# Pooling mixer, mLSTM and two gated feed-forward layers with RMS normalisation

A Trainium2 kernel in raw Bass, and a series of changes to it. Each change is traced through the code, then its result is given.

Weights stream as 171 numbered tiles: the SP queue loads each into one of two `wraw` slots, ScalarE writes its high part to `whi`, VectorE its low part to `wlo`, and TensorE multiplies into PSUM banks that VectorE empties. The residual lives in `h0` and later `h1`; ScalarE and VectorE build high and low parts of the scaled input, with sums of squares collected in `acc` for the norms. The mLSTM runs 4 heads of 8 chunks in hardware loops over `h`, with GpSimd staging `qkv` slices, TensorE making scores and state updates, and pairs of buffers alternating by chunk parity. Finally, the result is transposed, scaled per token into the two slots of `out_rows`, and stored by SP. All ordering between engines is by explicit semaphore counts, many seeded with `SEED` so that the first chunks pass their reuse waits.

## The inputs

The reference program's inputs, by name, type and shape:

~~~text
x: float32 [1, 1024, 1024]
pool_norm: float32 [1, 1024]
pool_w: float32 [1, 4, 256, 256]
pool_scale: float32 [1, 1024]
mlstm_norm: float32 [1, 1024]
mlstm_w_in: float32 [1, 1024, 3080]
mlstm_gate_bias: float32 [1, 8]
mlstm_head_norm: float32 [1, 1024]
mlstm_w_out: float32 [1, 1024, 1024]
ffn_norm: float32 [2, 1024]
ffn_w_in: float32 [2, 1024, 5632]
ffn_w_out: float32 [2, 2816, 1024]
final_norm: float32 [1024]
~~~

## The kernel

This version passes the check below. Parts that the changes do not touch are left out, as marked.

~~~python
from types import SimpleNamespace
import concourse.bass as bass
from concourse import mybir
from concourse.alu_op_type import AluOpType as ALU
F32 = mybir.dt.float32
F32R = mybir.dt.float32r
ACT = mybir.ActivationFunctionType
P = 128
D = 1024
NT = 1024
HALF = 512
KD = D // P
D_FF = 2816
NJ = D_FF // P
FFN_BLOCKS = [(0, 8), (8, 7), (15, 7)]
HEADS = 4
DQK = 128
DV = 256
QSCALE = DQK ** -0.5
CH = 128
NCH = NT // CH
EPS = 1e-6
NEG = -3.0e38
GROUPS = 4
PADT = 16
T_POOL = 0
T_FFN0 = 2
N_FFN = 2 * NJ + 3 * KD
T_GATE = T_FFN0 + N_FFN
T_QKV = T_GATE + 1
T_O = T_QKV + 16
T_OUT = T_O + 8
T_FFN1 = T_OUT + 8
T_END = T_FFN1 + N_FFN
G_POOL, G_SCALE, G_MLSTM, G_HEAD, G_FFN0, G_FFN1, G_FINAL = range(7)
def unit(n, half):
    return 2 * n + 12 + half
SEED = 4
GATE_STEPS = 12
def made(i):
    return i + (SEED + 1)
def freed(i):
    return i + (SEED - 1)
def build(nc, x, pool_norm, pool_w, pool_scale, mlstm_norm, mlstm_w_in, mlstm_gate_bias, mlstm_head_norm,
          mlstm_w_out, ffn_norm, ffn_w_in, ffn_w_out, final_norm, out):
    h_spill = nc.dram_tensor("h_spill", [P, KD, NT], F32, kind="Internal").ap()
    rows_dram = nc.dram_tensor("rows_dram", [HEADS, 2, NT], F32, kind="Internal").ap()
    base = (nc.sbuf_base + 31) // 32 * 32
    arena_bytes = 212 * 1024 - 4096 - 1024
    nc.alloc_sbuf_tensor("arena", [P, arena_bytes // 4], F32)
    cursor = [base]
    def at(name, shape, dt, offset=None):
        size = 4
        for s in shape[1:]:
            size *= s
        if offset is None:
            offset = cursor[0]
            cursor[0] += (size + 31) // 32 * 32
            assert cursor[0] <= base + arena_bytes, (name, cursor[0] - base)
        return nc.alloc_sbuf_tensor_at(name, shape, dt, offset=offset)
# ... lines 61 to 80 left out
    R = at("R", [P, NT], F32)
# ... lines 82 to 107 left out
    def core(name, shape):
        t = at(name, shape, F32, cursor_core[0])
        size = 4
        for s in shape[1:]:
            size *= s
        cursor_core[0] += (size + 31) // 32 * 32
        assert cursor_core[0] <= base + arena_bytes
        return t
    bc = core("bc", [P, 4, 2, CH])
    stage = core("stage", [P, 2, 4, CH])
    kwv = core("kwv", [P, 2, CH + DV + 1])
    dmat = core("dmat", [P, 2, CH])
    smat = core("smat", [P, 2, CH])
    qs = core("qs", [P, 2, CH])
    state = core("state", [P, DV + 1])
    hn = core("hn", [P, 2, DV])
    yt = core("yt", [P, 2, 2, CH])
    tiny = core("tiny", [P, 2, 8])
    minus_half = core("minus_half", [P, 1])
    bank = [nc.alloc_psum_tensor(f"bank{i}", [P, HALF], F32) for i in range(8)]
    names = """
    x_loaded gains_loaded bias_loaded gate_i_loaded raw_even raw_odd w_hi w_ready unit_done unit_read
    consts gains_t gains_ready xt_done xt_read sq_done acc_done acc_zeroed stat_done var_ready sd_ready rstd_ready
    pooled pool_chain pool_hi pool_ready x_hi x_ready
    silu_done silu_scaled act_hi a_ready
    spilled h_back rows_out gate_chain gate_act rows_final cols_done cols_ready o_sig o_ready
    staged tr_done kv_ready bc0 bc1 bc2 bc3 z_ready d_ready st_done s_ready qs_ready num_done cupd_done c_updated
    c_zeroed den_ready inv_ready ssq_ready var_c rs_ready tot_ready hn_ready ht_done y_ready y_hi y_lo core_consts
    waits_passed fin_scaled var_tok sd_tok rstd_tok_ready ft_done ft_read_v ft_read_a out_even out_odd
    """.split()
    s = SimpleNamespace(**{n: nc.alloc_semaphore(n) for n in names})
    raw_loaded = [s.raw_even, s.raw_odd]
    out_stored = [s.out_even, s.out_odd]
    bc_loaded = [s.bc0, s.bc1, s.bc2, s.bc3]
    halves = [slice(0, HALF), slice(HALF, NT)]
    def blk3(ap):
        return ap.rearrange("p (a n) -> p a n", a=1)
    def one(t, c, cols_):
        return t[:, bass.ds(c, 1), cols_]
    w_in_view = [ffn_w_in[l].rearrange("(k p) m -> p k m", p=P) for l in range(2)]
    w_out_view = [ffn_w_out[l].rearrange("(k p) m -> p k m", p=P) for l in range(2)]
    w_mix = mlstm_w_in[0].rearrange("(k p) m -> p k m", p=P)
    w_mix_out = mlstm_w_out[0].rearrange("(k p) m -> p k m", p=P)
    ffn_stages = []
    for l, n in ((0, T_FFN0), (1, T_FFN1)):
        for b, (j0, nb) in enumerate(FFN_BLOCKS):
            ffn_stages.append((l, n, j0, nb, b == 0, b == len(FFN_BLOCKS) - 1))
            n += 2 * nb + KD
# ... lines 156 to 159 left out
    def _(sp):
        for t in range(KD):
            sp.dma_start(x_tok[:, t, :], x[0, t * P:(t + 1) * P, :]).then_inc(s.x_loaded, 16)
        for r, g in enumerate([pool_norm[0], pool_scale[0], mlstm_norm[0], mlstm_head_norm[0], ffn_norm[0],
                               ffn_norm[1], final_norm]):
            sp.dma_start(gain_rows[r * KD:(r + 1) * KD, :], g.rearrange("(k p) -> k p", p=P)) \
              .then_inc(s.gains_loaded, 16)
        with nc.allow_non_contiguous_dma(reason="eight biases, one per partition"):
            for bias, h in ((bias_i, 0), (bias_f, HEADS)):
                sp.dma_start(bias[0:HEADS, :], mlstm_gate_bias[0, h:h + HEADS].rearrange("(h a) -> h a", a=1)) \
                  .then_inc(s.bias_loaded, 16)
        for t in range(2):
            sp.dma_start(wraw[:, t, :, :].rearrange("p (a b) m -> p a (b m)", b=2),
                         pool_w[0, 2 * t:2 * t + 2].rearrange("g (k p) m -> p (g k) m", p=P)) \
              .then_inc(raw_loaded[t], 16)
        def load(n, par, src, nb=KD):
            sp.wait_ge(s.w_ready, n - 1)
            sp.dma_start(wraw[:, par, 0:nb, :], src).then_inc(raw_loaded[par], 16)
        def ffn_loads(stage):
            l, n0, j0, nb, _, _ = stage
            with sp.Fori(0, nb) as j:
                for part in range(2):
                    load(n0 + part + 2 * j, (n0 + part) % 2,
                         w_in_view[l][:, :, bass.ds(j * P + (part * D_FF + j0 * P), P)])
            with sp.Fori(0, KD // 2) as c:
                for part in range(2):
                    load(n0 + 2 * nb + part + 2 * c, (n0 + part) % 2,
                         w_out_view[l][:, j0:j0 + nb, bass.ds(c * (2 * P) + part * P, P)], nb)
        for st in ffn_stages[:3]:
            ffn_loads(st)
        sp.wait_ge(s.w_ready, T_GATE - 1)
        gate_cols = 2 * HEADS * DQK + 2 * HEADS * DV
        sp.dma_start(wraw[:, T_GATE % 2, :, 0:HEADS], w_mix[:, :, gate_cols:gate_cols + HEADS]) \
          .then_inc(s.gate_i_loaded, 16)
        sp.wait_ge(s.gate_i_loaded, 16)
        sp.dma_start(wraw[:, T_GATE % 2, :, 32:32 + HEADS], w_mix[:, :, gate_cols + HEADS:gate_cols + 2 * HEADS]) \
          .then_inc(raw_loaded[T_GATE % 2], 16)
        def mix_loads(n0, c0, count):
            with sp.Fori(0, count // 2) as c:
                for part in range(2):
                    load(n0 + part + 2 * c, (n0 + part) % 2,
                         w_mix[:, :, bass.ds(c * (2 * P) + (c0 + part) * P, P)])
        sp.wait_ge(s.unit_read, unit(T_GATE - 1, 1) + 1)
        sp.dma_start(h_spill, h0[:, :, :]).then_inc(s.spilled, 16)
        mix_loads(T_QKV, 0, 16)
        sp.wait_ge(s.rows_final, 3)
        sp.dma_start(rows_dram, ri[0:HEADS, :, :]).then_inc(s.rows_out, 16)
        mix_loads(T_O, 16, 8)
        for part in range(2):
            load(T_OUT + part, (T_OUT + part) % 2, w_mix_out[:, :, part * P:(part + 1) * P]) if part == 0 else None
        sp.wait_ge(s.rows_out, 16)
        sp.wait_ge(s.o_ready, 16)
        sp.wait_ge(s.core_consts, 3)
        with sp.Fori(0, HEADS) as h:
            for c in range(NCH):
                sp.wait_ge(s.c_updated, h * NCH + (c + 1))
                sp.dma_start(bc[:, c % 4, :, :],
                             rows_dram[bass.ds(h, 1), :, c * CH:(c + 1) * CH].to_broadcast([P, 2, CH])) \
                  .then_inc(bc_loaded[c % 4], 16)
        sp.wait_ge(s.staged, 2 * SEED + 2 * HEADS * NCH)
        sp.wait_ge(s.spilled, 16)
        sp.dma_start(h1[:, :, :], h_spill).then_inc(s.h_back, 16)
        load(T_OUT + 1, (T_OUT + 1) % 2, w_mix_out[:, :, P:2 * P])
        with sp.Fori(1, KD // 2) as c:
            for part in range(2):
                load(T_OUT + part + 2 * c, (T_OUT + part) % 2,
                     w_mix_out[:, :, bass.ds(c * (2 * P) + part * P, P)])
        for st in ffn_stages[3:]:
            ffn_loads(st)
        for t in range(KD):
            sp.wait_ge(s.ft_read_v, t + 1)
            sp.wait_ge(s.ft_read_a, t + 1)
            sp.dma_start(out[0, t * P:(t + 1) * P, :], out_rows[:, t % 2, :]).then_inc(out_stored[t % 2], 16)
        for par in range(2):
            sp.wait_ge(out_stored[par], 16 * KD // 2)
    @blk.gpsimd
    def _(pool):
        g = nc.gpsimd
        for sem in (s.tr_done, s.z_ready, s.d_ready, s.st_done, s.s_ready, s.qs_ready, s.num_done,
                    s.cupd_done, s.c_updated, s.hn_ready, s.ht_done, s.y_ready, s.y_hi):
            pool.sem_inc(sem, SEED)
        pool.sem_inc(s.kv_ready, 2 * SEED)
        pool.sem_inc(s.staged, 2 * SEED)
        g.memset(ident[:, :], 0.0).then_inc(s.consts, 1)
        g.memset(ones[:, :], 1.0).then_inc(s.consts, 1)
        g.memset(causal[:, :], 0.0).then_inc(s.consts, 1)
        pool.wait_ge(s.consts, 3)
        g.affine_select(out=ident[:, :], in_=ident[:, :], compare_op=ALU.not_equal, fill=1.0, base=0,
                        pattern=[[-1, P]], channel_multiplier=1).then_inc(s.consts, 1)
        g.affine_select(out=causal[:, :], in_=causal[:, :], compare_op=ALU.is_ge, fill=NEG, base=0,
                        pattern=[[1, P]], channel_multiplier=-1).then_inc(s.consts, 1)
        for t in range(PADT):
            g.memset(inv_count[:, t:t + 1], 1.0 / (t + 1)).then_inc(s.consts, 1)
        pool.wait_ge(s.o_ready, 16)
        g.memset(minus_half[:, :], -0.5).then_inc(s.core_consts, 1)
        for p in range(2):
            g.memset(kwv[:, p, CH + DV:CH + DV + 1], 1.0).then_inc(s.core_consts, 1)
        def stage_chunk(h, c):
            i = h * NCH + c
            pool.wait_ge(s.st_done, freed(i))
            pool.wait_ge(s.qs_ready, freed(i))
            tok = slice(c * CH, (c + 1) * CH)
            g.tensor_copy(stage[:, c % 2, 0:1, :], qkv[:, bass.ds(h, 1), tok])
            g.tensor_copy(stage[:, c % 2, 1:2, :], qkv[:, bass.ds(h + HEADS, 1), tok]).then_inc(s.staged, 1)
            g.tensor_copy(stage[:, c % 2, 2:4, :], qkv[:, bass.ds(h * 2 + 2 * HEADS, 2), tok]).then_inc(s.staged, 1)
        pool.wait_ge(s.core_consts, 3)
        with pool.Fori(0, HEADS) as h:
            stage_chunk(h, 0)
            for c in range(NCH):
                if c + 1 < NCH:
                    stage_chunk(h, c + 1)
                pool.wait_ge(s.var_c, h * NCH + (c + 1))
                g.tensor_tensor(tiny[:, c % 2, 4:5], tiny[:, c % 2, 3:4], minus_half[:, :], ALU.pow) \
                 .then_inc(s.rs_ready, 1)
    @blk.tensor
    def _(pe):
        mmul = nc.tensor.matmul
        pe.wait_ge(s.consts, 5)
        pe.wait_ge(s.x_loaded, 16 * KD)
        for c in range(KD):
            for half in range(2):
                k = 2 * c + half
                if k >= 4:
                    pe.wait_ge(s.xt_read, k - 3)
                for t in range(4):
                    last = nc.tensor.transpose(bank[4 + k % 4][:, t * P:(t + 1) * P],
                                               x_tok[:, 4 * half + t, c * P:(c + 1) * P], ident[:, :])
                last.then_inc(s.xt_done, 1)
        pe.wait_ge(s.gains_loaded, 16 * 7)
        nc.tensor.transpose(bank[0][:, 0:56], gain_rows[0:56, :], ident[0:56, 0:56]).then_inc(s.gains_t, 1)
        def stats(index):
            for half in range(2):
                pe.wait_ge(s.acc_done, 2 * KD * (index + 1) - 1 + half)
                mmul(bank[4 + half][:, :], ones[:, :], acc[:, halves[half]], start=True, stop=True) \
                    .then_inc(s.stat_done, 1)
# ... lines 295 to 329 left out
        def pairs(n0, start, end, *args, **kw):
            with pe.Fori(start, end) as i:
                for part in range(2):
                    tile_products(2 * i + (n0 + part), (n0 + part) % 2, *args, **kw)
        def x_blocks(index):
            return lambda k, half: pe.wait_ge(s.x_ready, 2 * (KD * index + k) + half + 1)
        def ffn(stage, x_index):
            l, n0, j0, nb, first, _ = stage
            if first:
                tile_products(n0, n0 % 2, x_hi_of[l], x_lo_of[l], ready=x_blocks(x_index),
                              after_half=lambda half: stats(x_index + 1) if half == 0 else None)
                tile_products(n0 + 1, (n0 + 1) % 2, x_hi_of[l], x_lo_of[l])
            pairs(n0, int(first), nb, x_hi_of[l], x_lo_of[l])
            j_all = l * NJ + j0
            pairs(n0 + 2 * nb, 0, KD // 2, a_hi[l], a_lo[l], nb,
                  ready=lambda k, half: pe.wait_ge(s.a_ready, 2 * (j_all + k) + half + 1))
# ... lines 346 to 358 left out
        def scores(h, c):
            i, p = h * NCH + c, c % 2
            pe.wait_ge(s.staged, i * 2 + (2 * SEED + 2))
            pe.wait_ge(s.kv_ready, i * 2 + (2 * SEED - 2))
            for b in range(3):
                last = nc.tensor.transpose(bank[4 + p][:, b * CH:(b + 1) * CH], stage[:, p, 1 + b, :], ident[:, :])
            last.then_inc(s.tr_done, 1)
            pe.wait_ge(s.s_ready, freed(i))
            mmul(bank[6 + p][:, 0:CH], stage[:, p, 1, :], stage[:, p, 0, :], start=True, stop=True) \
                .then_inc(s.st_done, 1)
# ... lines 369 to 381 left out
        def h_transposed(h, c):
            i, p = h * NCH + c, c % 2
            pe.wait_ge(s.hn_ready, made(i))
            pe.wait_ge(s.y_ready, i + SEED)
            for b in range(2):
                last = nc.tensor.transpose(bank[3][:, b * CH:(b + 1) * CH], hn[:, p, b * CH:(b + 1) * CH],
                                           ident[:, :])
            last.then_inc(s.ht_done, 1)
        pe.wait_ge(s.unit_read, unit(T_O + 7, 1) + 1)
        pe.wait_ge(s.cols_ready, 1)
        with pe.Fori(0, HEADS) as h:
            scores(h, 0)
# ... lines 394 to 399 left out
            h_transposed(h, NCH - 1)
        pe.wait_ge(s.y_ready, SEED + HEADS * NCH)
        pe.wait_ge(s.c_updated, SEED + HEADS * NCH)
        pairs(T_OUT, 0, 4, xhi, xlo,
              ready=lambda k, half: pe.wait_ge(s.y_lo, (k // 2) * NCH + 4 * half + 4))
        for st in ffn_stages[3:]:
            ffn(st, 2)
        pe.wait_ge(s.acc_done, 2 * KD * 5)
        for t in range(KD):
            last = mmul(bank[4][:, t:t + 1], acc[:, t * P:(t + 1) * P], ones[:, 0:1], start=True, stop=True)
        last.then_inc(s.stat_done, 1)
        pe.wait_ge(s.fin_scaled, 2 * KD)
        pe.wait_ge(s.unit_read, unit(T_END - 1, 1) + 1)
        for t in range(KD):
            for part in range(2):
                k = 2 * t + part
                if t >= 2:
                    pe.wait_ge((s.ft_read_v, s.ft_read_a)[part], t - 1)
                for b in range(4):
                    last = nc.tensor.transpose(bank[k % 4][:, b * P:(b + 1) * P],
                                               x_fin[:, 4 * part + b, t * P:(t + 1) * P], ident[:, :])
                last.then_inc(s.ft_done, 1)
    @blk.scalar
    def _(act):
        fn = nc.scalar.activation
        def plain_wait():
            act.sem_inc(s.waits_passed, 1)
        def split_hi(n, par):
            act.wait_ge(raw_loaded[par], n * 8 + (16 - 8 * par))
            act.wait_ge(s.unit_done, n * 2 + (unit(0, 1) - 3))
            fn(whi[par][:, :, :], wraw[:, par, :, :], ACT.Copy).then_inc(s.w_hi, 1)
        def square(h, c, half, k):
            if not isinstance(k, int) or k >= 2:
                act.wait_ge(s.acc_done, k - 1)
            plain_wait()
            fn(blk3(sq[:, half, :]), one(h, c, halves[half]), ACT.Square).then_inc(s.sq_done, 1)
        def root(index):
            for half in range(2):
                act.wait_ge(s.var_ready, 2 * index + half + 1)
                fn(R[:, halves[half]], R[:, halves[half]], ACT.Sqrt).then_inc(s.sd_ready, 1)
        def high_of_x(h, c, half, gain_row, last=False, layer=0):
            plain_wait()
            fn(one(x_fin if last else x_hi_of[layer], c, halves[half]), one(h, c, halves[half]), ACT.Copy,
               scale=gain[:, gain_row, bass.ds(c, 1)]).then_inc(s.fin_scaled if last else s.x_hi, 1)
        for t in range(2):
            act.wait_ge(raw_loaded[t], 16)
            fn(whi[t][:, :, :], wraw[:, t, :, :], ACT.Copy).then_inc(s.w_hi, 1)
        for c in range(KD):
            for half in range(2):
                act.wait_ge(s.xt_read, 2 * c + half + 1)
                square(h0, c, half, 2 * c + half)
        root(0)
        act.wait_ge(s.gains_ready, 1)
        for c in range(KD):
            for half in range(2):
                act.wait_ge(s.pooled, 2 * c + half + 1)
                src = (pool_a, pool_b)[(c // 2) % 2]
                fn(a_hi[0][:, c, halves[half]], src[:, PADT + half * HALF:PADT + (half + 1) * HALF], ACT.Copy) \
                    .then_inc(s.pool_hi, 1)
        for c in range(KD):
            for half in range(2):
                act.wait_ge(s.unit_read, 2 * c + half + 1)
                high_of_x(h0, c, half, G_FFN0)
                square(h0, c, half, 2 * KD + 2 * c + half)
        split_hi(T_FFN0, 0)
        def ffn_in_pair(stage, j, stat_index=None):
            l, n0 = stage[:2]
            n, par = j * 2 + n0, n0 % 2
            jj = (j + (l * NJ + stage[2])) * 2
            split_hi(n + 1, 1 - par)
            if stat_index is not None:
                root(stat_index)
            for half in range(2):
                act.wait_ge(s.unit_read, n * 2 + (unit(0, half) + 1))
                fn(gate_buf[:, half, :], gate_buf[:, half, :], ACT.Silu).then_inc(s.silu_done, 1)
            split_hi(n + 2, par)
            for half in range(2):
                act.wait_ge(s.unit_read, (n + 1) * 2 + (unit(0, half) + 1))
                plain_wait()
                fn(one(a_hi[l], j, halves[half]), blk3(act_buf[:, half, :]), ACT.Copy).then_inc(s.act_hi, 1)
        def out_pair(n0, i, h, completes, gain_row, sq0, final=False, last=False):
            for part in range(2):
                n, par = i * 2 + (n0 + part), (n0 + part) % 2
                if not (last and part == 1):
                    split_hi(n + 1, 1 - par)
                if completes:
                    for half in range(2):
                        act.wait_ge(s.unit_read, n * 2 + (unit(0, half) + 1))
                        high_of_x(h, i * 2 + part, half, gain_row, final, int(h is h1))
                        square(h, i * 2 + part, half, i * 4 + (sq0 + 2 * part + half))
        def ffn(stage, stat_index, gain_row, sq0, final):
            l, n0, j0, nb, first, closes = stage
            if first:
                ffn_in_pair(stage, 0, stat_index)
            with act.Fori(int(first), nb) as j:
                ffn_in_pair(stage, j)
            final = final and closes
            with act.Fori(0, 3 if final else 4) as i:
                out_pair(n0 + 2 * nb, i, h_of[l], closes, gain_row, sq0, final)
            if final:
                out_pair(n0 + 2 * nb, 3, h_of[l], closes, gain_row, sq0, final, last=True)
        for st in ffn_stages[:3]:
            ffn(st, 1, G_MLSTM, 2 * KD * 2, False)
        split_hi(T_QKV, T_QKV % 2)
        root(2)
        act.wait_ge(s.bias_loaded, 32)
        act.wait_ge(s.unit_read, unit(T_GATE, 1) + 1)
        rows = slice(0, HEADS)
        fn(uu[rows, :], lf[rows, :], ACT.Abs, bias=bias_f[rows, :]).then_inc(s.gate_act, 1)
        fn(gi[rows, :], gi[rows, :], ACT.Identity, bias=bias_i[rows, :]).then_inc(s.gate_act, 1)
        act.wait_ge(s.gate_act, 1)
        fn(uu[rows, :], uu[rows, :], ACT.Exp, scale=-1.0).then_inc(s.gate_act, 1)
        act.wait_ge(s.gate_act, 3)
        fn(uu[rows, :], uu[rows, :], ACT.Ln, bias=1.0).then_inc(s.gate_act, 1)
        act.wait_ge(s.gate_chain, GATE_STEPS)
        fn(ri[rows, 1, :], ri[rows, 1, :], ACT.Exp).then_inc(s.rows_final, 1)
        fn(ww[rows, :], ww[rows, :], ACT.Exp).then_inc(s.rows_final, 1)
        fn(gi[rows, :], mm[rows, :], ACT.Exp, scale=-1.0).then_inc(s.rows_final, 1)
        with act.Fori(0, 8) as i:
            for part in range(2):
                n0 = T_QKV + part
                split_hi(i * 2 + (n0 + 1), (n0 + 1) % 2)
        with act.Fori(0, 4) as i:
            for part in range(2):
                n0 = T_O + part
                split_hi(i * 2 + (n0 + 1), (n0 + 1) % 2)
                for half in range(2):
                    act.wait_ge(s.unit_read, i * 4 + (unit(n0, half) + 1))
                    fn(gate_buf[:, half, :], gate_buf[:, half, :], ACT.Sigmoid).then_inc(s.o_sig, 1)
        def kv_by_token(h, c):
            i, p = h * NCH + c, c % 2
            act.wait_ge(s.tr_done, made(i))
            act.wait_ge(s.cupd_done, freed(i))
            plain_wait()
            fn(kwv[:, p, 0:CH], bank[4 + p][:, 0:CH], ACT.Copy, scale=cols[:, 1, c, bass.ds(h, 1)]) \
                .then_inc(s.kv_ready, 1)
            fn(kwv[:, p, CH:CH + DV], bank[4 + p][:, CH:CH + DV], ACT.Copy).then_inc(s.kv_ready, 1)
        def exp_d(h, c):
            i, p = h * NCH + c, c % 2
            act.wait_ge(s.z_ready, made(i))
            fn(dmat[:, p, :], dmat[:, p, :], ACT.Exp).then_inc(s.d_ready, 1)
        def y_high(h, c):
            i, p = h * NCH + c, c % 2
            act.wait_ge(s.y_ready, made(i))
            plain_wait()
            fn(xhi[:, bass.ds(h * 2, 2), c * CH:(c + 1) * CH], yt[:, p, :, :], ACT.Copy).then_inc(s.y_hi, 1)
        act.wait_ge(s.cols_ready, 1)
        act.wait_ge(s.core_consts, 3)
        act.wait_ge(s.unit_done, unit(T_O + 7, 1) + 1)
        with act.Fori(0, HEADS) as h:
            exp_d(h, 0)
            kv_by_token(h, 0)
            for c in range(NCH):
                i, p = h * NCH + c, c % 2
                if c + 1 < NCH:
                    exp_d(h, c + 1)
                act.wait_ge(s.inv_ready, i + 1)
                act.wait_ge(s.ht_done, freed(i))
                fn(hn[:, p, :], bank[p][:, 0:DV], ACT.Square, scale=tiny[:, p, 1:2],
                   accum_out=tiny[:, p, 2:3]).then_inc(s.ssq_ready, 1)
                if c + 1 < NCH:
                    kv_by_token(h, c + 1)
                if c:
                    y_high(h, c - 1)
                act.wait_ge(s.tot_ready, i + 1)
                fn(hn[:, p, :], bank[p][:, 0:DV], ACT.Copy, scale=tiny[:, p, 5:6]).then_inc(s.hn_ready, 1)
            y_high(h, NCH - 1)
        act.wait_ge(s.acc_zeroed, 5)
        with act.Fori(0, 4) as i:
            out_pair(T_OUT, i, h1, True, G_FFN1, 2 * KD * 3)
        for st in ffn_stages[3:]:
            ffn(st, 3, G_FINAL, 2 * KD * 4, True)
        act.wait_ge(s.var_tok, 1)
        fn(rstd_tok[:, :], rstd_tok[:, :], ACT.Sqrt).then_inc(s.sd_tok, 1)
        act.wait_ge(s.rstd_tok_ready, 1)
        for t in range(KD):
            act.wait_ge(s.ft_done, 2 * t + 2)
            if t >= 2:
                act.wait_ge(out_stored[t % 2], 16 * (t // 2))
            fn(out_rows[:, t % 2, HALF:], bank[(2 * t + 1) % 4][:, :], ACT.Copy, scale=rstd_tok[:, t:t + 1]) \
                .then_inc(s.ft_read_a, 1)
    @blk.vector
    def _(dve):
        v = nc.vector
        def split_lo(n, par):
            dve.wait_ge(s.w_hi, n + 1)
            v.tensor_tensor(wlo[par][:, :, :], wraw[:, par, :, :], whi[par][:, :, :].bitcast(F32), ALU.subtract) \
             .then_inc(s.w_ready, 1)
        def add_square(half, k):
            dve.wait_ge(s.sq_done, k + 1)
            if not isinstance(k, int) or k >= 2:
                dve.wait_ge(s.acc_done, k - 1)
            v.tensor_tensor(acc[:, halves[half]], acc[:, halves[half]], sq[:, half, :], ALU.add) \
             .then_inc(s.acc_done, 1)
        def rstd(index):
            for half in range(2):
                dve.wait_ge(s.stat_done, 2 * index + half + 1)
                v.tensor_scalar(R[:, halves[half]], bank[4 + half][:, :], 1.0 / D, EPS, ALU.mult, ALU.add) \
                 .then_inc(s.var_ready, 1)
            for half in range(2):
                dve.wait_ge(s.sd_ready, 2 * index + half + 1)
                v.reciprocal(R[:, halves[half]], R[:, halves[half]]).then_inc(s.rstd_ready, 1)
            v.memset(acc[:, :], 0.0).then_inc(s.acc_zeroed, 1)
            dve.wait_ge(s.rstd_ready, 2 * index + 2)
            dve.wait_ge(s.acc_zeroed, index + 2)
        v.memset(acc[:, :], 0.0).then_inc(s.acc_zeroed, 1)
        v.memset(pool_x[:, 0:PADT], 0.0)
        v.memset(pool_a[:, 0:PADT], 0.0)
        v.memset(pool_b[:, 0:PADT], 0.0).then_inc(s.pool_chain, 1)
        dve.wait_ge(s.acc_zeroed, 1)
        for c in range(KD):
            for half in range(2):
                k = 2 * c + half
                dve.wait_ge(s.xt_done, k + 1)
                v.tensor_copy(h0[:, c, halves[half]], bank[4 + k % 4][:, :]).then_inc(s.xt_read, 1)
                if k >= 1:
                    add_square((k - 1) % 2, k - 1)
        add_square(1, 2 * KD - 1)
        dve.wait_ge(s.gains_t, 1)
        v.tensor_copy(gain[:, :, :].rearrange("p a b -> p (a b)"), bank[0][:, 0:56]).then_inc(s.gains_ready, 1)
        split_lo(0, 0)
        split_lo(1, 1)
        rstd(0)
        dve.wait_ge(s.gains_ready, 1)
        dve.wait_ge(s.consts, 5 + PADT)
        dve.wait_ge(s.xt_read, 2 * KD)
        chain = [1]
        def link(ins):
            chain[0] += 1
            ins.then_inc(s.pool_chain, 1)
            dve.wait_ge(s.pool_chain, chain[0])
        link(v.memset(pool_x[:, 0:PADT], 0.0))
        for c in range(KD):
# ... lines 633 to 656 left out
        def low_of_x(h, c, half, gain_row, k, layer=0):
            dve.wait_ge(s.x_hi, k + 1)
            v.scalar_tensor_tensor(one(x_lo_of[layer], c, halves[half]), one(h, c, halves[half]),
                                   gain[:, gain_row, bass.ds(c, 1)],
                                   one(x_hi_of[layer], c, halves[half]).bitcast(F32), ALU.mult, ALU.subtract) \
             .then_inc(s.x_ready, 1)
# ... lines 663 to 673 left out
        def unit_bank(n0, half):
            return bank[2 * (n0 % 2) + half]
# ... lines 676 to 699 left out
        def out_pair(n0, i, h, completes, gain_row, x0, sq0, final=False, last=False):
            for part in range(2):
                n, par = i * 2 + (n0 + part), (n0 + part) % 2
                c = i * 2 + part
                if not (last and part == 1):
                    split_lo(n + 1, 1 - par)
                for half in range(2):
                    dve.wait_ge(s.unit_done, n * 2 + (unit(0, half) + 1))
                    v.tensor_tensor(one(h, c, halves[half]), blk3(bank[2 * par + half][:, :]),
                                    one(h, c, halves[half]), ALU.add).then_inc(s.unit_read, 1)
                    if completes:
                        dve.wait_ge(s.unit_read, n * 2 + (unit(0, half) + 1))
                        if not final:
                            low_of_x(h, c, half, gain_row, i * 4 + (x0 + 2 * part + half), int(h is h1))
                        add_square(half, i * 4 + (sq0 + 2 * part + half))
        def ffn(stage, stat_index, gain_row, x0, sq0, final):
            l, n0, j0, nb, first, closes = stage
            if first:
                ffn_in_pair(stage, 0, stat_index)
            with dve.Fori(int(first), nb) as j:
                ffn_in_pair(stage, j)
            final = final and closes
            with dve.Fori(0, 3 if final else 4) as i:
                out_pair(n0 + 2 * nb, i, h_of[l], closes, gain_row, x0, sq0, final)
            if final:
                out_pair(n0 + 2 * nb, 3, h_of[l], closes, gain_row, x0, sq0, final, last=True)
# ... lines 726 to 740 left out
        def glink(ins):
            gsteps[0] += 1
            ins.then_inc(s.gate_chain, 1)
            dve.wait_ge(s.gate_chain, gsteps[0])
        def by_chunk(ap):
            return ap.rearrange("p (c t) -> p c t", t=CH)
# ... lines 747 to 789 left out
        def log_d(h, c):
            i, p = h * NCH + c, c % 2
            dve.wait_ge(bc_loaded[c % 4], h * 32 + 16 * (c // 4 + 1))
            v.scalar_tensor_tensor(dmat[:, p, :], bc[:, c % 4, 0, :], cols[:, 0, c, bass.ds(h, 1)], causal[:, :],
                                   ALU.add, ALU.add).then_inc(s.z_ready, 1)
            dve.wait_ge(s.staged, i * 2 + (2 * SEED + 2))
            dve.wait_ge(s.num_done, freed(i))
            v.scalar_tensor_tensor(qs[:, p, :], stage[:, p, 0, :], QSCALE, bc[:, c % 4, 1, :], ALU.mult, ALU.mult) \
             .then_inc(s.qs_ready, 1)
        def weighted_scores(h, c):
            i, p = h * NCH + c, c % 2
            dve.wait_ge(s.d_ready, made(i))
            dve.wait_ge(s.st_done, made(i))
            v.scalar_tensor_tensor(smat[:, p, :], bank[6 + p][:, 0:CH], QSCALE, dmat[:, p, :], ALU.mult, ALU.mult) \
             .then_inc(s.s_ready, 1)
        def y_and_low(h, c, part):
            i, p = h * NCH + c, c % 2
            tok = slice(c * CH, (c + 1) * CH)
            if part == 0:
                dve.wait_ge(s.ht_done, made(i))
                v.tensor_tensor(yt[:, p, :, :], bank[3][:, 0:DV].rearrange("p (a t) -> p a t", a=2),
                                sig_o[:, bass.ds(h * 2, 2), tok], ALU.mult).then_inc(s.y_ready, 1)
            else:
                dve.wait_ge(s.y_hi, made(i))
                v.tensor_tensor(xlo[:, bass.ds(h * 2, 2), tok], yt[:, p, :, :],
                                xhi[:, bass.ds(h * 2, 2), tok].bitcast(F32), ALU.subtract).then_inc(s.y_lo, 1)
        dve.wait_ge(s.cols_ready, 1)
        dve.wait_ge(s.o_ready, 16)
        with dve.Fori(0, HEADS) as h:
            v.memset(state[:, :], 0.0).then_inc(s.c_zeroed, 1)
            log_d(h, 0)
            weighted_scores(h, 0)
            dve.wait_ge(s.c_zeroed, h + 1)
            for c in range(NCH):
                i, p = h * NCH + c, c % 2
                if c + 1 < NCH:
                    log_d(h, c + 1)
                dve.wait_ge(s.num_done, made(i))
                v.tensor_scalar(tiny[:, p, 6:7], bank[p][:, DV:DV + 1], -1.0, cols[:, 2, c, bass.ds(h, 1)],
                                ALU.mult, ALU.max).then_inc(s.den_ready, 1)
                dve.wait_ge(s.den_ready, i * 2 + 1)
                v.tensor_tensor(tiny[:, p, 0:1], bank[p][:, DV:DV + 1], tiny[:, p, 6:7], ALU.max) \
                 .then_inc(s.den_ready, 1)
                dve.wait_ge(s.den_ready, i * 2 + 2)
                v.reciprocal(tiny[:, p, 1:2], tiny[:, p, 0:1]).then_inc(s.inv_ready, 1)
                dve.wait_ge(s.cupd_done, made(i))
                dve.wait_ge(s.c_updated, i + SEED)
                v.scalar_tensor_tensor(state[:, :], state[:, :], bc[:, c % 4, 1, CH - 1:CH], bank[2][:, 0:DV + 1],
                                       ALU.mult, ALU.add).then_inc(s.c_updated, 1)
                if c + 1 < NCH:
                    weighted_scores(h, c + 1)
                dve.wait_ge(s.ssq_ready, i + 1)
                v.tensor_scalar(tiny[:, p, 3:4], tiny[:, p, 2:3], 1.0 / DV, EPS, ALU.mult, ALU.add) \
                 .then_inc(s.var_c, 1)
                if c:
                    y_and_low(h, c - 1, 0)
                dve.wait_ge(s.rs_ready, i + 1)
                dve.wait_ge(s.inv_ready, i + 1)
                v.tensor_tensor(tiny[:, p, 5:6], tiny[:, p, 1:2], tiny[:, p, 4:5], ALU.mult) \
                 .then_inc(s.tot_ready, 1)
                if c:
                    y_and_low(h, c - 1, 1)
            y_and_low(h, NCH - 1, 0)
            y_and_low(h, NCH - 1, 1)
        dve.wait_ge(s.y_hi, SEED + HEADS * NCH)
        dve.wait_ge(s.y_lo, HEADS * NCH)
        v.memset(acc[:, :], 0.0).then_inc(s.acc_zeroed, 1)
        dve.wait_ge(s.acc_zeroed, 5)
        dve.wait_ge(s.h_back, 16)
        with dve.Fori(0, 4) as i:
            out_pair(T_OUT, i, h1, True, G_FFN1, 2 * KD * 2, 2 * KD * 3)
        for st in ffn_stages[3:]:
            ffn(st, 3, G_FINAL, None, 2 * KD * 4, True)
        dve.wait_ge(s.stat_done, 9)
        v.tensor_scalar(rstd_tok[:, :], bank[4][:, 0:KD], 1.0 / D, EPS, ALU.mult, ALU.add).then_inc(s.var_tok, 1)
        dve.wait_ge(s.sd_tok, 1)
        v.reciprocal(rstd_tok[:, :], rstd_tok[:, :]).then_inc(s.rstd_tok_ready, 1)
        dve.wait_ge(s.rstd_tok_ready, 1)
        for t in range(KD):
            dve.wait_ge(s.ft_done, 2 * t + 1)
            if t >= 2:
                dve.wait_ge(out_stored[t % 2], 16 * (t // 2))
            v.tensor_scalar(out_rows[:, t % 2, 0:HALF], bank[(2 * t) % 4][:, :], rstd_tok[:, t:t + 1], None,
                            ALU.mult).then_inc(s.ft_read_v, 1)
    block.__exit__(None, None, None)
_INS = ["x", "pool_norm", "pool_w", "pool_scale", "mlstm_norm", "mlstm_w_in", "mlstm_gate_bias",
        "mlstm_head_norm", "mlstm_w_out", "ffn_norm", "ffn_w_in", "ffn_w_out", "final_norm"]
_OUTS = [((1, NT, D), "float32")]
def kernel(**inputs):
    import numpy as _np
    import concourse.bacc as _bacc
    from concourse import mybir as _mybir
    from concourse.bass_utils import run_bass_kernel_spmd as _run
    nc = _bacc.Bacc("TRN2", target_bir_lowering=False, num_devices=1)
    arrays, args = {}, []
    for name in _INS:
        a = _np.ascontiguousarray(inputs[name])
        arrays[f"in_{name}_dram"] = a
        args.append(nc.dram_tensor(f"in_{name}_dram", a.shape, _mybir.dt.from_np(a.dtype), kind="ExternalInput").ap())
    for i, (shape, dtype) in enumerate(_OUTS):
        dt = _mybir.dt.from_np(_np.dtype(dtype))
        args.append(nc.dram_tensor(f"out_{i}_dram", shape, dt, kind="ExternalOutput").ap())
# ... lines 892 to 896 left out
~~~

## The check

Each version is built for the chip and then run in the instruction-level simulator with its race detector on. The run must end, and the outputs must be finite and agree with the reference within bounds. A version can fail by a data race (a PSUM bank conflict among them), a semaphore race, a deadlock, NaN or inf, wrong values, a read of memory that it has not written, or a refusal by the build. The simulator fills memory that was never written with NaN and refuses most reads of bytes that still belong to an earlier tile.

## Change 1, to the kernel above

~~~diff
--- before.py
+++ after.py
@@ -133,11 +133,10 @@
     spilled h_back rows_out gate_chain gate_act rows_final cols_done cols_ready o_sig o_ready
     staged tr_done kv_ready bc0 bc1 bc2 bc3 z_ready d_ready st_done s_ready qs_ready num_done cupd_done c_updated
     c_zeroed den_ready inv_ready ssq_ready var_c rs_ready tot_ready hn_ready ht_done y_ready y_hi y_lo core_consts
-    waits_passed fin_scaled var_tok sd_tok rstd_tok_ready ft_done ft_read_v ft_read_a out_even out_odd
+    waits_passed fin_scaled var_tok sd_tok rstd_tok_ready ft_done ft_read_v ft_read_a out_stored
     """.split()
     s = SimpleNamespace(**{n: nc.alloc_semaphore(n) for n in names})
     raw_loaded = [s.raw_even, s.raw_odd]
-    out_stored = [s.out_even, s.out_odd]
     bc_loaded = [s.bc0, s.bc1, s.bc2, s.bc3]
     halves = [slice(0, HALF), slice(HALF, NT)]
     def blk3(ap):
@@ -229,9 +228,8 @@
         for t in range(KD):
             sp.wait_ge(s.ft_read_v, t + 1)
             sp.wait_ge(s.ft_read_a, t + 1)
-            sp.dma_start(out[0, t * P:(t + 1) * P, :], out_rows[:, t % 2, :]).then_inc(out_stored[t % 2], 16)
-        for par in range(2):
-            sp.wait_ge(out_stored[par], 16 * KD // 2)
+            sp.dma_start(out[0, t * P:(t + 1) * P, :], out_rows[:, t % 2, :]).then_inc(s.out_stored, 16)
+        sp.wait_ge(s.out_stored, 16 * KD)
     @blk.gpsimd
     def _(pool):
         g = nc.gpsimd
@@ -575,7 +573,7 @@
         for t in range(KD):
             act.wait_ge(s.ft_done, 2 * t + 2)
             if t >= 2:
-                act.wait_ge(out_stored[t % 2], 16 * (t // 2))
+                act.wait_ge(s.out_stored, 16 * (t - 1))
             fn(out_rows[:, t % 2, HALF:], bank[(2 * t + 1) % 4][:, :], ACT.Copy, scale=rstd_tok[:, t:t + 1]) \
                 .then_inc(s.ft_read_a, 1)
     @blk.vector
@@ -868,7 +866,7 @@
         for t in range(KD):
             dve.wait_ge(s.ft_done, 2 * t + 1)
             if t >= 2:
-                dve.wait_ge(out_stored[t % 2], 16 * (t // 2))
+                dve.wait_ge(s.out_stored, 16 * (t - 1))
             v.tensor_scalar(out_rows[:, t % 2, 0:HALF], bank[(2 * t) % 4][:, :], rstd_tok[:, t:t + 1], None,
                             ALU.mult).then_inc(s.ft_read_v, 1)
     block.__exit__(None, None, None)
~~~

The change replaces the semaphores `out_even` and `out_odd` with one semaphore, `out_stored`, counted across all output stores. Two things are to be checked: whether `out_stored` at `16 * (t - 1)` proves that the store from `out_rows[:, t % 2, :]` issued at `t - 2` has landed, and whether the last wait, for `16 * KD`, covers every store to `out`.

SP issues store t after `ft_read_v` and `ft_read_a` reach `t + 1`. Iterations 0 and 1 on ScalarE and VectorE skip the `if t >= 2` wait, so store 1 is issued without any wait on store 0, and both can be in flight and adding to `out_stored` at once. At t = 2 both engines wait for 16 * (2 - 1) = 16 before they overwrite `out_rows[:, 0, :]`, the source of store 0.

Each store spans 128 partitions. The DMA page of the Trainium skill says that such a transfer is spread over 16 DMA engines, each adding 1 when its own share lands. Eight engines that have finished both stores give 8 + 8 = 16, while the other eight still owe their shares of store 0. The wait passes, and `v.tensor_scalar(out_rows[:, t % 2, 0:HALF]` can replace rows that store 0 has yet to read. A count of 16 does not identify store 0, so the semaphore wait is a race, on a chip too.

The last wait asks for 16 * 8 = 128, the sum of all eight stores, and is reached only when every share has landed. That place holds.

Verdict: it fails with a semaphore race.

Result: the version failed with a semaphore race.

~~~text
SemaphoreRace: DVE (I-7777) waits for semaphore $178 out_stored >= 16, which can be met by SP (I-616) (incremented it to 16) and also by SP (I-619) (incremented it to 32): on hardware the wait may pass after either.
~~~

## Change 2, to the kernel above

~~~diff
--- before.py
+++ after.py
@@ -530,7 +530,6 @@
             i, p = h * NCH + c, c % 2
             act.wait_ge(s.tr_done, made(i))
             act.wait_ge(s.cupd_done, freed(i))
-            plain_wait()
             fn(kwv[:, p, 0:CH], bank[4 + p][:, 0:CH], ACT.Copy, scale=cols[:, 1, c, bass.ds(h, 1)]) \
                 .then_inc(s.kv_ready, 1)
             fn(kwv[:, p, CH:CH + DV], bank[4 + p][:, CH:CH + DV], ACT.Copy).then_inc(s.kv_ready, 1)
@@ -541,7 +540,6 @@
         def y_high(h, c):
             i, p = h * NCH + c, c % 2
             act.wait_ge(s.y_ready, made(i))
-            plain_wait()
             fn(xhi[:, bass.ds(h * 2, 2), c * CH:(c + 1) * CH], yt[:, p, :, :], ACT.Copy).then_inc(s.y_hi, 1)
         act.wait_ge(s.cols_ready, 1)
         act.wait_ge(s.core_consts, 3)
~~~

The change removes the `plain_wait()` calls from `kv_by_token` and `y_high`, so their activations follow their waits directly. Two things are to be checked: whether the waits on `tr_done`, `cupd_done` and `y_ready` can be carried by activations whose operands are addressed with the loop register `h`, and whether no wait depends on the count of `waits_passed`.

In `kv_by_token`, ScalarE waits for `tr_done` at `made(i)` = i + 5 and `cupd_done` at `freed(i)` = i + 3. Both counters start at 4, so these mean that chunk i is transposed into `bank[4 + p]` and that chunk i - 2 is finished with `kwv[:, p]`. `y_high` waits for `y_ready` at i + 5, which VectorE raises when it has written `yt[:, p, :, :]` for chunk i. The register `h` supplies operand offsets, `bass.ds(h, 1)` and `bass.ds(h * 2, 2)`, and enters the wait values through i; the waits stand earlier in ScalarE's own stream. VectorE's `log_d` already has a wait straight in front of an instruction addressed with `bass.ds(h, 1)`. The Trainium skill's PSUM page says that ScalarE's queue is strict FIFO, so the first activation starts after both waits and the second `kwv` activation comes behind it.

`plain_wait` adds 1 to `waits_passed`, and the change drops two such additions in each of the 32 chunks. No printed line waits on `waits_passed`, and the consumers count other semaphores: `scores` waits on `kv_ready` at `i * 2 + (2 * SEED - 2)`, and `y_and_low` on `y_hi` at `made(i)`. The activations still raise those, two and one per chunk.

Verdict: it passes the check.

Result: the version passed the check.

## Change 3, on top of change 2

~~~diff
--- before.py
+++ after.py
@@ -437,9 +437,8 @@
             for half in range(2):
                 act.wait_ge(s.var_ready, 2 * index + half + 1)
                 fn(R[:, halves[half]], R[:, halves[half]], ACT.Sqrt).then_inc(s.sd_ready, 1)
-        def high_of_x(h, c, half, gain_row, last=False, layer=0):
-            plain_wait()
-            fn(one(x_fin if last else x_hi_of[layer], c, halves[half]), one(h, c, halves[half]), ACT.Copy,
+        def high_of_x(h, c, half, gain_row, last=False):
+            fn(one(x_fin if last else xhi, c, halves[half]), one(h, c, halves[half]), ACT.Copy,
                scale=gain[:, gain_row, bass.ds(c, 1)]).then_inc(s.fin_scaled if last else s.x_hi, 1)
         for t in range(2):
             act.wait_ge(raw_loaded[t], 16)
@@ -475,7 +474,6 @@
             split_hi(n + 2, par)
             for half in range(2):
                 act.wait_ge(s.unit_read, (n + 1) * 2 + (unit(0, half) + 1))
-                plain_wait()
                 fn(one(a_hi[l], j, halves[half]), blk3(act_buf[:, half, :]), ACT.Copy).then_inc(s.act_hi, 1)
         def out_pair(n0, i, h, completes, gain_row, sq0, final=False, last=False):
             for part in range(2):
@@ -485,7 +483,7 @@
                 if completes:
                     for half in range(2):
                         act.wait_ge(s.unit_read, n * 2 + (unit(0, half) + 1))
-                        high_of_x(h, i * 2 + part, half, gain_row, final, int(h is h1))
+                        high_of_x(h, i * 2 + part, half, gain_row, final)
                         square(h, i * 2 + part, half, i * 4 + (sq0 + 2 * part + half))
         def ffn(stage, stat_index, gain_row, sq0, final):
             l, n0, j0, nb, first, closes = stage
@@ -530,6 +528,7 @@
             i, p = h * NCH + c, c % 2
             act.wait_ge(s.tr_done, made(i))
             act.wait_ge(s.cupd_done, freed(i))
+            plain_wait()
             fn(kwv[:, p, 0:CH], bank[4 + p][:, 0:CH], ACT.Copy, scale=cols[:, 1, c, bass.ds(h, 1)]) \
                 .then_inc(s.kv_ready, 1)
             fn(kwv[:, p, CH:CH + DV], bank[4 + p][:, CH:CH + DV], ACT.Copy).then_inc(s.kv_ready, 1)
@@ -540,6 +539,7 @@
         def y_high(h, c):
             i, p = h * NCH + c, c % 2
             act.wait_ge(s.y_ready, made(i))
+            plain_wait()
             fn(xhi[:, bass.ds(h * 2, 2), c * CH:(c + 1) * CH], yt[:, p, :, :], ACT.Copy).then_inc(s.y_hi, 1)
         act.wait_ge(s.cols_ready, 1)
         act.wait_ge(s.core_consts, 3)
~~~

The change restores `plain_wait()` in `kv_by_token` and `y_high`, removes it from `high_of_x` and `ffn_in_pair`, and makes `high_of_x` write `xhi` instead of `x_hi_of[layer]`. Two things are to be checked: whether `xhi` is free to write and is the buffer `low_of_x` and `ffn` read in both layers, and whether the activations left without `plain_wait()` can carry their `unit_read` waits.

In the version it starts from, `high_of_x` writes `x_hi_of[layer]`; `low_of_x` on VectorE and TensorE's `ffn` read that same list. During the eight `T_OUT` tiles, `pairs(T_OUT, 0, 4, xhi, xlo,` contracts every tile over all eight blocks of `xhi` while ScalarE fills layer 1's blocks. That version computes right values, so `x_hi_of[1]` and `xhi` are different bytes.

Layer 0 keeps its buffer if `x_hi_of[0]` is `xhi`, which a line left out decides; layer 1 cannot. Now the first activation of layer 1 writes block 0 of `xhi` and raises `x_hi` to 33. VectorE calls `low_of_x` with layer `int(h is h1)` = 1, waits for 2 * KD * 2 + 1 = 33, passes, and reads block 0 of `x_hi_of[1]`, which its producer no longer fills. `at` can overlay tensors by `offset`: if those bytes still belong to an earlier tensor the read is refused.

A second fault is that tile `T_OUT + 1` can find block 0 of `xhi` overwritten. The read of `x_hi_of[1]` is met first: it follows the first write directly, within half 0 of tile `T_OUT`.

The activations without `plain_wait()` still stand behind their `unit_read` waits in ScalarE's stream, so that place holds.

Verdict: it reads memory that it has not written, or goes out of bounds.

Result: the version read memory that it had not written, or went out of bounds.

~~~text
RuntimeError: Attempt to read data for sbuf tensor x_hi1_72 (id: 30) accessed memory that's potentially conflicting with
  - qkv_77 (line 60, 
~~~
